# A change to a kernel

A Trainium2 kernel in raw Bass. Each change is traced through the code before it is run; then its result is given, and at the end why.

## The inputs

From the reference program:

~~~python
D_MODEL = 1024
BATCH = 1
SEQ = 512
DEPTH = 1
N_META = 16
MIX_WIDTH = D_MODEL
ATTN_WIDTH = MIX_WIDTH // 2
CONV_WIDTH = MIX_WIDTH - ATTN_WIDTH
HEAD_DIM = 64
N_ATTN_HEADS = ATTN_WIDTH // HEAD_DIM
Q_BLOCK = 128
CONV_K = 3
N_EXPERTS = 32
TOP_K = 4
D_FF = D_MODEL
SWIGLU_LIMIT = 7.0
SWIGLU_ALPHA = 1.702
MOE_BLOCK = 128
RMS_EPS = 1e-6
PROJ_WIDTH = 3 * ATTN_WIDTH + 3 * CONV_WIDTH
kernel_name = "hymba_stickbreak_shortconv_moe"
_drawn_inputs = setup_inputs
def setup_inputs(seed: int = 0) -> dict:
    key = jax.random.key(seed)
    ks = jax.random.split(key, 20)
    f32 = jnp.float32
    nrm = lambda k, s, sc: jax.random.normal(k, s, f32) * sc
    return {
        "x": nrm(ks[0], (BATCH, SEQ, D_MODEL), 1.0),
        "meta_tokens": nrm(ks[1], (N_META, D_MODEL), 1.0),
        "g_mix": 1.0 + nrm(ks[2], (DEPTH, D_MODEL), 0.02),
        "w_in": nrm(ks[3], (DEPTH, D_MODEL, PROJ_WIDTH), D_MODEL ** -0.5),
        "g_attn_out": 1.0 + nrm(ks[4], (DEPTH, ATTN_WIDTH), 0.02),
        "conv_w": nrm(ks[5], (DEPTH, CONV_K, CONV_WIDTH), CONV_K ** -0.5),
        "conv_b": nrm(ks[6], (DEPTH, CONV_WIDTH), 0.02),
        "g_conv_out": 1.0 + nrm(ks[7], (DEPTH, CONV_WIDTH), 0.02),
        "w_out": nrm(ks[8], (DEPTH, MIX_WIDTH, D_MODEL), MIX_WIDTH ** -0.5),
        "g_ffn": 1.0 + nrm(ks[9], (DEPTH, D_MODEL), 0.02),
        "w_router": nrm(ks[10], (DEPTH, D_MODEL, N_EXPERTS), D_MODEL ** -0.5),
        "b_router": nrm(ks[11], (DEPTH, N_EXPERTS), 0.01),
        "w_gu": nrm(ks[12], (DEPTH, N_EXPERTS, D_MODEL, 2 * D_FF), D_MODEL ** -0.5),
        "b_gu": nrm(ks[13], (DEPTH, N_EXPERTS, 2 * D_FF), 0.01),
        "w_down": nrm(ks[14], (DEPTH, N_EXPERTS, D_FF, D_MODEL), D_FF ** -0.5),
        "b_down": nrm(ks[15], (DEPTH, N_EXPERTS, D_MODEL), 0.01),
        "g_final": 1.0 + nrm(ks[16], (D_MODEL,), 0.02),
    }
def setup_inputs(seed=0):
    import zlib
    import numpy as np
    out = dict(_drawn_inputs(seed))
    spreads = {}
    factors = {'b_gu': 8.0, 'b_down': 8.0, 'g_final': 2.861}
    for name, (base, spread) in spreads.items():
        noise = np.random.default_rng([zlib.crc32(name.encode()), seed]).standard_normal(out[name].shape)
        drawn = base * np.exp(spread * noise) if base else spread * noise
        out[name] = __import__('jax').numpy.asarray(drawn.astype(out[name].dtype))
    for name, factor in factors.items():
        out[name] = (out[name] * factor).astype(out[name].dtype)
    return out
~~~

## The kernel

This version passes the check below. Parts that the changes do not touch are left out, as marked.

~~~python
from contextlib import ExitStack
import concourse.bass as bass
from concourse import mybir
F32 = mybir.dt.float32
F32R = mybir.dt.float32r
BF16 = mybir.dt.bfloat16
I32 = mybir.dt.int32
U32 = mybir.dt.uint32
ALU = mybir.AluOpType
ACT = mybir.ActivationFunctionType
AX = mybir.AxisListType
P = 128
D = 1024
KD = D // P
T = 512
NT = T // P
META = 16
TM = META + T
AW = 512
HEADS, HD = 8, 64
CW = 512
NC_ = AW // P
TAPS = 3
UT = T + TAPS - 1
E, TOPK = 32, 4
FF = 1024
NF = FF // P
EPS = 1e-6
LIMIT, ALPHA = 7.0, 1.702
SLOTS = 96
BLOCKS = -(-T // SLOTS)
EXTRA = T * TOPK // SLOTS
ITEMS = E + EXTRA + 3
KEYS = 24
assert EXTRA + 3 <= KEYS
SKIP = float(1 << 20)
GU_UNITS = 2 * KD
UNITS = GU_UNITS + NF
BY_ALL = range(UNITS)
BY_POOL = (3, 7, 11, 15, 20, 22)
BY_DVE = tuple(u for u in BY_ALL if u not in BY_POOL)
TURN_AFTER = 3
STAGES = 4
assert GU_UNITS % STAGES == 0 and UNITS % STAGES == 0
def through(by, it, u, skip=0):
    c = sum(1 for m in by if skip <= m <= u)
    return c if it is None else it * len(by) + (len(by) + c)
def free_again(it, u, skip=0):
    c = u - STAGES + 1 - skip
    if it is None:
        return c if c > 0 else None
    return it * UNITS + (UNITS + c)
def step_of(by, it, u):
    mine = [m for m in by if m < GU_UNITS]
    return 1 + (len(by) - len(mine) if it is None and u == mine[-1] else 0)
def build(nc, x, meta_tokens, g_mix, w_in, g_attn_out, conv_w, conv_b, g_conv_out, w_out, g_ffn,
          w_router, b_router, w_gu, b_gu, w_down, b_down, g_final, out):
    with ExitStack() as ctx:
        def sb(name, shape, dt=F32):
            return ctx.enter_context(nc.sbuf_tensor(name, shape, dt))
        def sem(name):
            return ctx.enter_context(nc.semaphore(name))
        ffn_rows = nc.dram_tensor("ffn_rows", [T, D], F32, kind="Internal").ap()
        choice_rows = nc.dram_tensor("choice_rows", [T * TOPK, D], F32, kind="Internal").ap()
        WIN_SLOTS = 3
        GROUP = KD * 512
        TEMPS = 2 * GROUP
        ROWS_AT = WIN_SLOTS * GROUP
        MIX = ROWS_AT + 3 * D + P
        HEADS_AT = MIX + KD * TM
        PAIR = 2 * FF
        LATE_AT = 12 * PAIR
        RING = LATE_AT + 3450
        ring = sb("ring", [P, RING])
        MISC = KD * T + NC_ * UT
        misc = sb("misc", [P, MISC])
        res = sb("res", [P, NT, D])
        def view(t, start, *shape, rows=P, dt=None):
            n = 1
            for s in shape:
                n *= s
            v = t[0:rows, start:start + n]
            if len(shape) == 2:
                v = v.rearrange("p (a b) -> p a b", b=shape[1])
            elif len(shape) == 3:
                v = v.rearrange("p (a b c) -> p a b c", b=shape[1], c=shape[2])
            return v
# ... lines 88 to 101 left out
        NA, NSP, NW = 2, 3, 3
# ... lines 103 to 121 left out
        LATE = at
# ... lines 123 to 150 left out
        before = sb("before", [P, P], BF16)
        ones_h = sb("ones_h", [P, P], BF16)
        vecT = sb("vecT", [P, 32])
        G_MIX, G_ATT, G_CONV, CONV_W, CONV_B = 0, 8, 12, 16, 28
# ... lines 155 to 178 left out
        row_tab = sb("row_tab", [SLOTS, ITEMS + 1], U32)
        row_idx = sb("row_idx", [SLOTS, 1], U32)
        banks = [ctx.enter_context(nc.psum_tensor(f"bank{i}", [P, 512], F32)) for i in range(8)]
# ... lines 182 to 191 left out
        const_step, glu_part, glu_read, row_moved, final_step = sem("const_step"), sem("glu_part"), sem("glu_read"), sem("row_moved"), sem("final_step")
        squares, sq_dve, rms_act = sem("squares"), sem("sq_dve"), sem("rms_act")
        xn_ready, xn_turned = sem("xn_ready"), sem("xn_turned")
        vec_turned, vec_ready, bgu_hi, bgu_ready = sem("vec_turned"), sem("vec_ready"), sem("bgu_hi"), sem("bgu_ready")
        w_hi, w_lo, w_used, proj_act, proj_dve = sem("w_hi"), sem("w_lo"), sem("w_used"), sem("proj_act"), sem("proj_dve")
        scaled_ready, hT_hi = sem("scaled_ready"), sem("hT_hi")
        hT_lo = [sem(f"hT_lo{i}") for i in range(2)]
# ... lines 199 to 209 left out
            sem("onehot_ready"), sem("idx_summed"), sem("idx_copied"), sem("idx_step"), sem("idx_ready"), sem("prep_step"))
        xs_in, xs_turned, xsT_hi, xsT_lo = sem("xs_in"), sem("xs_turned"), sem("xsT_hi"), sem("xsT_lo")
        hid_turned, hidT_hi, hidT_lo = sem("hid_turned"), sem("hidT_hi"), sem("hidT_lo")
        gate_ready, sig_done, hid_ready, sel_ready = (
            sem("gate_ready"), sem("sig_done"), sem("hid_ready"), sem("sel_ready"))
        ys_ready, y_out = sem("ys_ready"), sem("y_out")
        picked_in = [sem(f"picked_in{i}") for i in range(2 * NT)]
        final_in, final_sum, final_sq, final_rt, final_ready, stored = (
            sem("final_in"), sem("final_sum"), sem("final_sq"), sem("final_rt"), sem("final_ready"), sem("stored"))
        HALF_K, HALF_U = TM // 2, UT // 2 + 1
        def cols_of(kind, h):
            if kind == "k":
                return h * HALF_K, HALF_K
            return (0, HALF_U) if h == 0 else (HALF_U, UT - HALF_U)
        jobs = [("k", c, h) for c in range(NC_) for h in range(2)]
        jobs += [("q", c, 0) for c in range(NC_)]
        jobs += [("v", m, 0) for m in range(NT + 1)]
        HEAD_JOBS = len(jobs)
        jobs += [(kind, c, h) for kind in ("cx", "cc") for c in range(NC_) for h in range(2)]
        jobs += [("cb", c, 0) for c in range(NC_)]
        GROUP_OF = {"q": 0, "k": 1, "v": 2, "cb": 3, "cc": 4, "cx": 5}
        LOADS = ["k", "q", "v", "cx", "cc", "cb"]
        SLOT_OF = {kind: n for n, kind in enumerate(LOADS)}
        HEAD_UNITS = [(kind, c, kh) for kind in ("k", "q") for c in range(NC_) for kh in range(2)] + [("v", k, 0) for k in range(KD)]
        CONV_UNITS = [(kind, c, kh) for kind in ("cx", "cc", "cb") for c in range(NC_) for kh in range(2)]
        w_units = HEAD_UNITS + CONV_UNITS
        def jobs_of(t):
            kind, c, _ = w_units[t]
            return [n for n, j in enumerate(jobs) if j[0] == kind and (kind == "v" or j[1] == c)]
        def last_unit(n):
            return max(t for t in range(len(w_units)) if n in jobs_of(t))
        def bank_no(n):
            kind, c, h = jobs[n]
            return {"k": 2 * (c % 2) + h, "q": 4 + c % 2, "v": (0, 1, 2, 3, 6)[c] if kind == "v" else 0,
                    "cx": 4 + h, "cc": 4 + h, "cb": 4 + c % 2}[kind]
        def bank_holder(n):
            return max([m for m in range(n) if bank_no(m) == bank_no(n)], default=None)
        def job_bank(n):
            return banks[bank_no(n)]
        def evac_by_act(n):
            return (n < HEAD_JOBS and n % 2 == 0) or jobs[n][0] == "cx"
        def evac_wait(eng, n):
            by = [evac_by_act(m) for m in range(n + 1)]
            if by[n]:
                eng.wait_ge(proj_act, sum(by))
            else:
                eng.wait_ge(proj_dve, n + 1 - sum(by))
        def last_job(kind):
            return max(n for n, j in enumerate(jobs) if j[0] == kind)
        att_items = [(2 * c + hh, b) for c in range(HEADS // 2) for b in (3, 2, 1, 0, -1) for hh in range(2)]
        NI = len(att_items)
        LB = 4
        OB = 6
        H0 = len(HEAD_UNITS)
        unit_at = {3 * (m // 2) + 1 + m % 2: H0 + m for m in range(len(CONV_UNITS))}
        split_at = {step - 1: t for step, t in unit_at.items()}
        read_step = {}
        for step, t in unit_at.items():
            for n in jobs_of(t):
                read_step[n] = step + 1
        tap_step = {}
        for m in range(NC_):
            u_there = read_step[jobs.index(("cc", m, 1))]
            tap_step[u_there + 1] = [(0, m)]
            tap_step[u_there + 2] = [(1, m), (2, m)]
            assert u_there + 2 < read_step[jobs.index(("cb", m, 0))]
        assert max(read_step.values()) + 1 < NI
        def span(b):
            return (P * b, P) if b >= 0 else (0, META)
# ... lines 279 to 281 left out
        def _(sp_):
            def load_gu(e, g):
                src = w_gu[0, e, g * P:(g + 1) * P, :] if isinstance(e, int) else \
                    w_gu[0, bass.ds(e, 1), g * P:(g + 1) * P, :].rearrange("o r f -> (o r) f")
                sp_.dma_start(gu_pair[g], src.rearrange("p (s f) -> p s f", s=2)).then_inc(gu_in[g], 16)
            def load_dn(e, g, place=None, landed=None):
                src = w_down[0, e, 2 * g * P:2 * (g + 1) * P, :] if isinstance(e, int) else \
                    w_down[0, bass.ds(e, 1), 2 * g * P:2 * (g + 1) * P, :].rearrange("o r d -> (o r) d")
                sp_.dma_start(dn_pair[g] if place is None else place, src.rearrange("(f p) d -> p f d", p=P)).then_inc(dn_in[g] if landed is None else landed, 16)
            sp_.dma_start(meta_rows, meta_tokens[:, :]).then_inc(x_in[NT], 16)
            for i in range(NT):
                sp_.dma_start(res[:, i, :], x[0, i * P:(i + 1) * P, :]).then_inc(x_in[i], 16)
            for src, at_, n in ((g_mix[0], G_MIX, 8), (g_attn_out[0], G_ATT, 4), (g_conv_out[0], G_CONV, 4), (conv_b[0], CONV_B, 4)):
                sp_.dma_start(vec_rows[at_:at_ + n, :], src.rearrange("(a b) -> a b", b=P)).then_inc(vec_in, 16)
            sp_.dma_start(vec_rows[CONV_W:CONV_W + 12, :], conv_w[0].rearrange("t (a b) -> (t a) b", b=P)).then_inc(vec_in, 16)
            for n, kind in enumerate(LOADS):
# ... lines 298 to 301 left out
                if n == 1:
                    for r in range(2):
                        sp_.dma_start(bgu_rows[r * E:(r + 1) * E, :], b_gu[0]).then_inc(bgu_in, 16)
            sp_.wait_ge(w_used, len(w_units))
            sp_.dma_start(wo, w_out[0].rearrange("(k p) f -> p k f", p=P)).then_inc(wo_in, 16)
            sp_.wait_ge(nscaled, 2 * NC_)
# ... lines 308 to 332 left out
            with sp_.Fori(0, but_two) as it:
                e2 = sp_.value_load(item_e[0:1, bass.ds(it + 2, 1)], min_val=0, max_val=E - 1)
                e1 = sp_.value_load(item_e[0:1, bass.ds(it + 1, 1)], min_val=0, max_val=E - 1)
                for g in range(KD):
                    sp_.wait_ge(unit_used, it * UNITS + (UNITS + 2 * g + 2))
                    load_gu(e2, g)
                for g in range(NF // 2):
                    sp_.wait_ge(unit_used, it * UNITS + (UNITS + GU_UNITS + 2 * g + 2))
                    load_dn(e1, g)
            e1 = sp_.value_load(item_e[0:1, bass.ds(but_two + 1, 1)], min_val=0, max_val=E - 1)
            for g in range(NF // 2):
                sp_.wait_ge(unit_used, but_two * UNITS + (UNITS + 2 * g + 2))
                load_dn(e1, g, gu_pair[g], gu_in[g])
            full = sp_.value_load(trips[0:1, 0:1], min_val=E - 1, max_val=E - 1 + EXTRA)
            sp_.wait_ge(unit_used, through(BY_ALL, full, UNITS - 1, GU_UNITS))
            sp_.dma_start(g_final_b, g_final.rearrange("(a d) -> a d", a=1).to_broadcast([P, D])).then_inc(final_in, 16)
            sp_.wait_ge(y_out, full * 16 + 48)
            for i in range(NT):
                for half in range(2):
# ... lines 352 to 356 left out
            sp_.wait_ge(stored, 16 * NT)
        @block.tensor
        def _(pe):
            pe.wait_ge(ident_ready, 1)
            pe.wait_ge(vec_in, 5 * 16)
            pe.transpose(banks[4][:, 0:32], vec_rows[:, :], ident[0:32, 0:32]).then_inc(vec_turned, 1)
            for n in range(NT + 1):
                rows = META if n == 0 else P
                pe.wait_ge(xn_ready, n + 1)
                if n >= 2:
                    pe.wait_ge(scaled_ready, n - 1)
                src = xn[n % 2]
                for c in range(KD):
                    b = banks[2 * (n % 2) + c // 4]
                    mm = pe.transpose(b[:, (c % 4) * P:(c % 4) * P + rows], src[0:rows, c * P:(c + 1) * P], ident[0:rows, 0:rows])
                mm.then_inc(xn_turned, 1)
            pe.wait_ge(hT_lo[0], NT // 2 + 1)
            pe.wait_ge(hT_lo[1], NT // 2)
            def project(t):
                kind, c, kh = w_units[t]
                first, last = (c == 0, c == KD - 1) if kind == "v" else (kh == 0, kh == 1)
                pe.wait_ge(w_lo, t + 1)
                for n in jobs_of(t):
                    _, m, h = jobs[n]
                    b = job_bank(n)
                    if first:
                        held = bank_holder(n)
                        if held is not None:
                            evac_wait(pe, held)
                        elif bank_no(n) == 4:
                            pe.wait_ge(vec_ready, 1)
                    for r in range(1 if kind == "v" else 4):
                        if kind == "v":
                            k = c
                            lo, rows = (0, META) if m == 0 else (META + (m - 1) * P, P)
                            o = b[0:rows, :]
                        else:
                            k = 4 * kh + r
                            if kind == "k":
                                lo, cols = cols_of(kind, h)
                            elif kind in ("cx", "cc"):
                                lo, cols = cols_of(kind, h)
                                lo += TM - UT
                            else:
                                lo, cols = META, T
                            o = b[:, 0:cols]
                        for p_, (x_half, w_half) in enumerate(((0, 0), (1, 0), (0, 1))):
                            w = wpart[t % 2][w_half]
                            lhs, rhs = (hT[x_half][:, k, lo:lo + rows], w) if kind == "v" else \
                                (w[:, r * P:(r + 1) * P], hT[x_half][:, k, lo:lo + cols])
                            mm = pe.matmul(o, lhs, rhs, start=(first and r == 0 and p_ == 0),
                                           stop=(last and (kind == "v" or r == 3) and p_ == 2))
                mm.then_inc(w_used, 1)
            for t in range(len(HEAD_UNITS)):
                project(t)
            def width_norm(part):
                for c in range(NC_):
                    pe.wait_ge(nsq, part * NC_ + c + 1)
                    mm = pe.matmul(banks[4 + part][:, :], ones[:, :], sq[part][c], start=(c == 0), stop=(c == NC_ - 1))
                mm.then_inc(nsum, 1)
# ... lines 417 to 420 left out
            for s in range(NI + 4):
# ... lines 422 to 430 left out
                if 2 <= s < NI + 2:
# ... lines 432 to 434 left out
                    L = banks[i % LB]
# ... lines 436 to 469 left out
            def turn_row_tile(i):
                pe.wait_ge(row_ready, i + 1)
                if i >= 1:
                    pe.wait_ge(rowT_ready, 2 * i)
                for c in range(KD):
                    mm = pe.transpose(banks[4 + c // 4][:, (c % 4) * P:(c % 4 + 1) * P], rows2[i % 2][:, c * P:(c + 1) * P], ident[:, :])
                mm.then_inc(row_turned, 1)
            def router(i):
                pe.wait_ge(rowT_ready, 2 * (i + 1))
                if i == 0:
                    pe.wait_ge(late_in, 64)
                if i >= 1:
                    pe.wait_ge(route, i)
                for k in range(KD):
                    mm = pe.matmul(banks[6][:, 0:E], rowsT[i % 2][:, k, :], w_router_sb[:, k, :], start=(k == 0), stop=(k == KD - 1))
                mm.then_inc(logit_done, 1)
# ... lines 486 to 512 left out
            def sum_ids(n):
                pe.wait_ge(onehot_ready, n + 1)
                for m in range(NT):
                    mm = pe.matmul(banks[7][0:SLOTS, 504:508], onehot[:, m, :], ids[:, m, :], start=(m == 0), stop=(m == NT - 1))
                mm.then_inc(idx_summed, 1)
            def turn(src, turned):
                for c in range(KD):
                    mm = pe.transpose(banks[6 + c // 4][:, (c % 4) * SLOTS:(c % 4 + 1) * SLOTS], src[:, c * P:(c + 1) * P], ident[0:SLOTS, 0:SLOTS])
                mm.then_inc(turned, 1)
            def lower_ready(it, u, skip=0):
                by, done = (BY_POOL, lo_pool) if u in BY_POOL else (BY_DVE, lo_dve)
                pe.wait_ge(done, through(by, it, u, skip))
            def split_product(out_bank, lhs, k, s, q, start, stop):
                for n, (x_half, w_half) in enumerate(((0, 0), (0, 1), (1, 0))):
                    mm = pe.matmul(out_bank[0:SLOTS, :], lhs[:, x_half, k, :], stage[:, s, w_half, q * 512:(q + 1) * 512],
                                   start=(start and n == 0), stop=(stop and n == 2))
                return mm
            def gu_unit(it, u):
                k, s = u // 2, u % 2
                lower_ready(it, u)
                for q in range(2):
                    mm = split_product(banks[2 * s + q], xsT, k, u % STAGES, q, False, k == KD - 1)
                mm.then_inc(unit_used, step_of(BY_ALL, it, u))
            def gate_and_up_biases():
                for b in range(4):
                    pe.matmul(banks[b][0:SLOTS, :], sel[:, :], bgu[:, b * 512:(b + 1) * 512], start=True, stop=False)
            def down_units(it, skip=0):
                for v in range(NF):
                    u = GU_UNITS + v
                    lower_ready(it, u, skip)
                    for q in range(2):
                        mm = split_product(banks[4 + q], hidT, v, u % STAGES, q, v == 0, v == NF - 1)
                    mm.then_inc(unit_used, 1)
                    if v == TURN_AFTER and not skip:
                        pe.wait_ge(xs_in, it * 16 + 48)
                        turn(xs, xs_turned)
# ... lines 549 to 571 left out
            with pe.Fori(0, trip) as it:
# ... lines 573 to 578 left out
                for u in range(GU_UNITS):
# ... lines 580 to 582 left out
                    if u == 5:
                        pe.wait_ge(idx_copied, it + 3)
                        pe.wait_ge(hid_ready, it * 2 + 2)
                        turn(hid, hid_turned)
                pe.wait_ge(hidT_hi, it + 1)
                pe.wait_ge(hidT_lo, it + 1)
                pe.wait_ge(ys_ready, it + 1)
                down_units(it)
            pe.wait_ge(xsT_hi, trip + 2)
            pe.wait_ge(xsT_lo, trip + 2)
            pe.wait_ge(hid_ready, trip * 2 + 2)
            turn(hid, hid_turned)
            pe.wait_ge(glu_read, trip * 2 + 2)
            pe.wait_ge(gate_ready, trip * 2 + 2)
            for m in range(2 * NT):
                if m >= 4:
                    pe.wait_ge(base_ready, m - 3)
                pe.matmul(banks[m % 4][:, :], gates_T[:, m // 2, :], b_down_sb[:, (m % 2) * 512:(m % 2 + 1) * 512],
                          start=True, stop=True).then_inc(bias_done, 1)
            pe.wait_ge(hidT_hi, trip + 1)
            pe.wait_ge(hidT_lo, trip + 1)
            pe.wait_ge(ys_ready, trip + 1)
            down_units(trip, GU_UNITS)
        @block.scalar
        def _(act):
            def w_upper(t):
                kind, c, kh = w_units[t]
                act.wait_ge(win_in[SLOT_OF[kind]], 16)
                if t >= 2:
                    act.wait_ge(w_used, t - 1)
                w, dst = win[SLOT_OF[kind]], wpart[t % 2][0]
                if kind == "v":
                    ins = act.activation(dst, w[:, c, :], ACT.Copy)
                else:
                    ins = act.activation(dst.rearrange("p (a b) -> p a b", b=P), w[:, 4 * kh:4 * kh + 4, c * P:(c + 1) * P], ACT.Copy)
                ins.then_inc(w_hi, 1)
            act.wait_ge(eps_ready, 1)
            for n in range(NT + 1):
                act.wait_ge(x_in[NT if n == 0 else n - 1], 16)
                src = meta_rows if n == 0 else res[:, n - 1, :]
                rows = META if n == 0 else P
                if n >= 2:
                    act.wait_ge(squares, n - 1)
                act.activation(squared[n % 2][0:rows, :], src, ACT.Square, accum_out=ss[0:rows, n:n + 1]).then_inc(squares, 1)
                act.wait_ge(squares, n + 1)
                act.activation(rs[0:rows, n:n + 1], ss[0:rows, n:n + 1], ACT.Sqrt, scale=1.0 / D, bias=eps_t[0:rows, :]).then_inc(rms_act, 1)
            for n in range(NT + 1):
                lo, rows = (0, META) if n == 0 else (META + (n - 1) * P, P)
                act.wait_ge(scaled_ready, n + 1)
                act.activation(hT[0][:, :, lo:lo + rows], scaled[n % 2][:, :, 0:rows], ACT.Copy).then_inc(hT_hi, 1)
                if n == NT - 1:
                    w_upper(0)
                    w_upper(1)
            for t in range(2, len(HEAD_UNITS) + 2):
                if t < len(HEAD_UNITS):
                    w_upper(t)
                if t == len(HEAD_UNITS) // 2:
                    act.wait_ge(bgu_in, 32)
                    act.activation(bgu[0:2 * E, :], bgu_rows, ACT.Copy).then_inc(bgu_hi, 1)
                for n in range(HEAD_JOBS):
                    if evac_by_act(n) and last_unit(n) == t - 2:
                        kind, c, h = jobs[n]
                        b = job_bank(n)
                        act.wait_ge(w_used, t - 1)
                        if kind == "k":
# ... lines 648 to 683 left out
            def one_over_root(part):
                act.wait_ge(nsum, part + 1)
                act.activation(root[part], banks[4 + part][:, :], ACT.Ln, scale=1.0 / AW, bias=eps_t[:, :]).then_inc(nroot, 1)
                act.wait_ge(nroot, 2 * part + 1)
                act.activation(rstd[part], root[part], ACT.Exp, scale=-0.5).then_inc(nroot, 1)
# ... lines 689 to 714 left out
            def upper(it, u, skip=0):
                if u < GU_UNITS or skip:
                    m = u - skip
                    act.wait_ge(gu_in[m // 2], 16 if it is None else it * 16 + 32)
                    src = gu_pair[m // 2][:, m % 2, :]
                else:
                    act.wait_ge(dn_in[(u - GU_UNITS) // 2], it * 16 + 16)
                    src = dn_pair[(u - GU_UNITS) // 2][:, u % 2, :]
                free = free_again(it, u, skip)
                if free is not None:
                    act.wait_ge(unit_used, free)
                act.activation(stage[:, u % STAGES, 0, :], src, ACT.Copy).then_inc(hi_done, step_of(BY_ALL, it, u))
            def upper_turned(dst, done):
                for c in range(2):
                    ins = act.activation(dst[:, 0, 4 * c:4 * c + 4, :], banks[6 + c][:, 0:4 * SLOTS].rearrange("p (a b) -> p a b", b=SLOTS), ACT.Copy)
                ins.then_inc(done, 1)
            def sigmoid(n, q):
                act.wait_ge(gate_ready, n * 2 + (q + 1))
                act.activation(sig_t[:, q * 512:(q + 1) * 512], gate_t[:, q * 512:(q + 1) * 512], ACT.Sigmoid, scale=ALPHA).then_inc(sig_done, 1)
            def outputs_out(it):
                act.wait_ge(unit_used, it * UNITS + UNITS)
                act.wait_ge(y_out, it * 16 + 16)
                for c in range(2):
                    ins = act.activation(ys[:, 512 * c:512 * (c + 1)], banks[4 + c][0:SLOTS, :], ACT.Copy)
                ins.then_inc(ys_ready, 1)
            act.wait_ge(xs_turned, 1)
            upper_turned(xsT, xsT_hi)
# ... lines 742 to 750 left out
            with act.Fori(0, trip) as it:
                for u in range(UNITS):
# ... lines 753 to 755 left out
                    if u == 9:
                        act.wait_ge(hid_turned, it + 1)
                        act.wait_ge(unit_used, it * UNITS + UNITS)
                        upper_turned(hidT, hidT_hi)
                    if u in (20, 21):
# ... lines 761 to 763 left out
                    if u == GU_UNITS + TURN_AFTER + 4:
                        act.wait_ge(xs_turned, it + 3)
                        act.wait_ge(unit_used, it * UNITS + (UNITS + GU_UNITS))
                        upper_turned(xsT, xsT_hi)
            for u in range(GU_UNITS, UNITS):
                if u == GU_UNITS + 2:
                    outputs_out(trip)
                    act.wait_ge(hid_turned, trip + 1)
                    upper_turned(hidT, hidT_hi)
                upper(trip, u, GU_UNITS)
            act.wait_ge(unit_used, through(BY_ALL, trip, UNITS - 1, GU_UNITS))
            act.wait_ge(y_out, trip * 16 + 32)
            for c in range(2):
                ins = act.activation(ys[:, 512 * c:512 * (c + 1)], banks[4 + c][0:SLOTS, :], ACT.Copy)
            ins.then_inc(ys_ready, 1)
            for i in range(NT):
                act.wait_ge(final_sum, TOPK * (i + 1))
# ... lines 781 to 786 left out
        def _(v):
            v.memset(eps_t[:, :], EPS)
            v.memset(ss[:, :], 1.0).then_inc(eps_ready, 1)
            def scale_rows(n):
                src = meta_rows if n == 0 else res[:, n - 1, :]
                rows = META if n == 0 else P
                v.wait_ge(rms_act, n + 1)
                v.reciprocal(rs[0:rows, n:n + 1], rs[0:rows, n:n + 1]).then_inc(sq_dve, 1)
                v.wait_ge(sq_dve, n + 1)
                v.tensor_scalar(xn[n % 2][0:rows, :], src, rs[0:rows, n:n + 1], None, ALU.mult).then_inc(xn_ready, 1)
            def gain_rows(n):
                lo, rows = (0, META) if n == 0 else (META + (n - 1) * P, P)
                v.wait_ge(xn_turned, n + 1)
                if n >= 2:
                    v.wait_ge(hT_lo[n % 2], n // 2)
                for c in range(2):
                    src = banks[2 * (n % 2) + c][:, :].rearrange("p (a b) -> p a b", b=P)[:, :, 0:rows]
                    gain = vecT[:, G_MIX + 4 * c:G_MIX + 4 * c + 4].rearrange("p (a b) -> p a b", b=1).to_broadcast([P, 4, rows])
                    ins = v.tensor_tensor(scaled[n % 2][:, 4 * c:4 * c + 4, 0:rows], src, gain, ALU.mult)
                ins.then_inc(scaled_ready, 1)
            def input_lower(n):
                lo, rows = (0, META) if n == 0 else (META + (n - 1) * P, P)
                v.wait_ge(hT_hi, n + 1)
                v.tensor_tensor(hT[1][:, :, lo:lo + rows], scaled[n % 2][:, :, 0:rows], hT[0][:, :, lo:lo + rows].bitcast(F32), ALU.subtract).then_inc(hT_lo[0], 1)
            def w_lower(t):
                kind, c, kh = w_units[t]
                v.wait_ge(w_hi, t + 1)
                w, (hi, dst) = win[SLOT_OF[kind]], wpart[t % 2]
                if kind == "v":
                    ins = v.tensor_tensor(dst, w[:, c, :], hi.bitcast(F32), ALU.subtract)
                else:
                    ins = v.tensor_tensor(dst.rearrange("p (a b) -> p a b", b=P), w[:, 4 * kh:4 * kh + 4, c * P:(c + 1) * P],
                                          hi.bitcast(F32).rearrange("p (a b) -> p a b", b=P), ALU.subtract)
                ins.then_inc(w_lo, 1)
            scale_rows(0)
            v.wait_ge(vec_turned, 1)
            v.tensor_copy(vecT[:, :], banks[4][:, 0:32]).then_inc(vec_ready, 1)
            v.wait_ge(vec_ready, 1)
            for n in range(NT + 1):
                if n < NT:
                    scale_rows(n + 1)
                gain_rows(n)
                if n % 2 == 1:
                    input_lower(n - 1)
            w_lower(0)
            input_lower(NT)
            w_lower(1)
            def vec(col):
                return vecT[:, col:col + 1]
            steps = [0]
            def conv(ins):
                steps[0] += 1
                ins.then_inc(conv_step, 1)
            def read_out(n):
                kind, c, h = jobs[n]
                b = job_bank(n)
                v.wait_ge(w_used, last_unit(n) + 1)
                if kind == "k":
                    ins = v.tensor_copy(kT[:, c, h * HALF_K:(h + 1) * HALF_K], b[:, 0:HALF_K])
                elif kind == "q":
                    ins = v.tensor_scalar(qT[:, c, :], b[:, :], HD ** -0.5, None, ALU.mult)
                elif kind == "v":
                    rows = META if c == 0 else P
                    ins = v.tensor_copy(vN[0:rows, c, :], b[0:rows, :])
                elif kind == "cc":
                    lo, cols = cols_of(kind, h)
                    u = uT[:, c, lo:lo + cols]
                    evac_wait(v, jobs.index(("cx", c, h)))
                    ins = v.tensor_tensor(u, b[:, 0:cols], u, ALU.mult)
                else:
                    o = mixT[:, NC_ + c, :]
                    v.wait_ge(conv_step, TAPS * (c + 1))
                    ins = v.tensor_tensor(o, b[:, :], o, ALU.mult)
                ins.then_inc(proj_dve, 1)
            def conv_tap(tap, m):
                o = mixT[:, NC_ + m, :]
                if tap == 0:
                    evac_wait(v, jobs.index(("cc", m, 1)))
                    conv(v.tensor_scalar(o, uT[:, m, 0:T], vec(CONV_W + m), vec(CONV_B + m), ALU.mult, ALU.add))
                else:
                    v.wait_ge(conv_step, TAPS * m + tap)
                    conv(v.scalar_tensor_tensor(out=o, in0=uT[:, m, tap:tap + T], scalar=vec(CONV_W + 4 * tap + m),
                                                in1=o, op0=ALU.mult, op1=ALU.add))
            for t in range(2, len(HEAD_UNITS) + 2):
                if t < len(HEAD_UNITS):
                    w_lower(t)
                for n in range(HEAD_JOBS):
                    if not evac_by_act(n) and last_unit(n) == t - 2:
                        read_out(n)
            v.memset(bgu[2 * E:P, :].bitcast(F32), 0.0)
            v.wait_ge(bgu_hi, 1)
            v.tensor_tensor(bgu[E:2 * E, :], bgu_rows[E:2 * E, :], bgu[E:2 * E, :].bitcast(F32), ALU.subtract).then_inc(bgu_ready, 1)
            v.wait_ge(bgu_ready, 1)
            v.wait_ge(slots_ready, 1)
            v.wait_ge(rows_ready, 1)
            def width_norm(part):
                v.wait_ge(nroot, 2 * part + 2)
                for c in range(NC_):
                    o = mixT[:, c + (0 if part else NC_), :]
                    g = vec((G_ATT if part else G_CONV) + c)
                    v.scalar_tensor_tensor(out=o, in0=o, scalar=g, in1=rstd[part], op0=ALU.mult, op1=ALU.mult).then_inc(nscaled, 1)
# ... lines 888 to 927 left out
            def late(*shape, dt=None):
                nonlocal at_
                n = 1
                for q in shape:
                    n *= q
                r = view(ring, at_, *shape)
                at_ += n
                return r
            v.tensor_copy(item_all[:, 0:E], slot_no[:, 0:E]).then_inc(first_items, 1)
            v.memset(shift[:, 0:E], 0.0).then_inc(first_items, 1)
            v.memset(row_idx[:, :], int(SKIP)).then_inc(bufs_clear, 1)
            v.memset(row_tab[:, 0:1], int(SKIP)).then_inc(bufs_clear, 1)
            v.wait_ge(late_in, 64)
            for i in range(NT):
# ... lines 942 to 956 left out
            def step(ins):
                chain[0] += 1
                ins.then_inc(route, 1)
                v.wait_ge(route, chain[0])
# ... lines 961 to 992 left out
            def select_bias(number):
                v.tensor_scalar(sel[:, :], item_all[:, number].to_broadcast([P, SLOTS]), bgu_row[:, 0:1], None, ALU.is_equal).then_inc(sel_ready, 1)
            def prepare(n, number):
                e = n if isinstance(n, int) else v.value_load(item_e[0:1, number], min_val=0, max_val=E - 1)
                if not isinstance(n, int) or n > 0:
                    v.wait_ge(idx_summed, n)
                v.tensor_copy(ids[:, :, 3:4], choice[:, :, bass.ds(e, 1)]).then_inc(prep_step, 1)
                v.tensor_scalar(place_i[:, :].rearrange("p (a b) -> p a b", b=1), place[:, :, bass.ds(e, 1)], shift[:, number], None, ALU.add).then_inc(prep_step, 1)
                v.wait_ge(prep_step, n * 2 + 2)
                v.tensor_tensor(onehot[:, :, :], slot_no[:, :].rearrange("p (a s) -> p a s", a=1).to_broadcast([P, NT, SLOTS]),
                                place_i[:, :].rearrange("p (a b) -> p a b", b=1).to_broadcast([P, NT, SLOTS]), ALU.is_equal).then_inc(onehot_ready, 1)
            def indices(n, column):
                v.wait_ge(idx_summed, n + 1)
                v.tensor_copy(slot_f[:, :], banks[7][0:SLOTS, 504:508]).then_inc(idx_copied, 1)
                v.wait_ge(idx_copied, n + 1)
                v.tensor_scalar(slot_g[:, 0:1], slot_f[:, 2:3], -SKIP, SKIP, ALU.mult, ALU.add).then_inc(idx_step, 1)
                v.wait_ge(idx_step, n * 3 + 1)
                v.scalar_tensor_tensor(out=slot_g[:, 1:2], in0=slot_f[:, 0:1], scalar=slot_f[:, 1:2], in1=slot_g[:, 0:1], op0=ALU.add, op1=ALU.add).then_inc(idx_step, 1)
                v.wait_ge(idx_step, n * 3 + 2)
                v.tensor_tensor(row_tab[:, column], slot_g[:, 1:2], slot_f[:, 3:4], ALU.add).then_inc(idx_step, 1)
                if not isinstance(n, int) or n > 0:
                    v.wait_ge(xs_in, n * 16)
                v.tensor_scalar(tok_idx[:, :], slot_g[:, 1:2], 0.25, None, ALU.mult).then_inc(idx_ready, 1)
# ... lines 1016 to 1058 left out
            assert at_ <= RING
            def lower(it, u, skip=0):
                if u < GU_UNITS or skip:
                    m = u - skip
                    v.wait_ge(gu_in[m // 2], 16 if it is None else it * 16 + 32)
                    src = gu_pair[m // 2][:, m % 2, :]
                else:
                    v.wait_ge(dn_in[(u - GU_UNITS) // 2], it * 16 + 16)
                    src = dn_pair[(u - GU_UNITS) // 2][:, u % 2, :]
                v.wait_ge(hi_done, through(BY_ALL, it, u, skip))
                v.tensor_tensor(stage[:, u % STAGES, 1, :], src, stage[:, u % STAGES, 0, :].bitcast(F32), ALU.subtract).then_inc(lo_dve, step_of(BY_DVE, it, u))
            def lower_turned(dst, upper_done, n, done):
                v.wait_ge(upper_done, n + 1)
                for c in range(2):
                    ins = v.tensor_tensor(dst[:, 1, 4 * c:4 * c + 4, :], banks[6 + c][:, 0:4 * SLOTS].rearrange("p (a b) -> p a b", b=SLOTS),
                                          dst[:, 0, 4 * c:4 * c + 4, :].bitcast(F32), ALU.subtract)
                ins.then_inc(done, 1)
            def half(t, q):
                return t[:, q * 512:(q + 1) * 512]
            def read_gate_and_up(n, used, q):
                v.wait_ge(unit_used, used)
                if not isinstance(n, int):
                    v.wait_ge(hid_ready, n * 2)
                v.tensor_scalar(half(gate_t, q), banks[q][0:SLOTS, :], LIMIT, None, ALU.min).then_inc(gate_ready, 1)
                v.tensor_scalar(half(lin_t, q), banks[2 + q][0:SLOTS, :], LIMIT, -LIMIT, ALU.min, ALU.max).then_inc(glu_read, 1)
            def glu(n, q):
                v.wait_ge(gate_ready, n * 2 + (q + 1))
                v.wait_ge(glu_read, n * 2 + (q + 1))
                v.scalar_tensor_tensor(out=half(lin_t, q), in0=half(lin_t, q), scalar=1.0, in1=half(gate_t, q), op0=ALU.add, op1=ALU.mult).then_inc(glu_part, 1)
            def hidden(n, q):
                v.wait_ge(glu_part, n * 2 + (q + 1))
                v.wait_ge(sig_done, n * 2 + (q + 1))
                if not isinstance(n, int):
                    v.wait_ge(hid_turned, n)
                v.tensor_tensor(half(hid, q), half(lin_t, q), half(sig_t, q), ALU.mult).then_inc(hid_ready, 1)
# ... lines 1094 to 1119 left out
            with v.Fori(0, trip) as it:
                for u in range(UNITS):
                    if u in BY_DVE:
                        lower(it, u)
                    if u == 10:
                        v.wait_ge(y_out, it * 16 + 16)
                        v.wait_ge(idx_step, it * 3 + 3)
                        v.wait_ge(bufs_clear, 4)
                        v.tensor_copy(row_idx[:, :], row_tab[:, bass.ds(it, 1)]).then_inc(row_moved, 1)
                    if u == 4:
                        v.wait_ge(unit_used, it * UNITS + (UNITS + 1))
                        indices(it + 2, bass.ds(it + 3, 1))
                        select_bias(bass.ds(it + 2, 1))
# ... lines 1133 to 1136 left out
                    if u == 19:
                        for q in range(2):
                            read_gate_and_up(it + 1, it * UNITS + (UNITS + GU_UNITS), q)
                        for q in range(2):
                            glu(it + 1, q)
                    if u == 21:
                        for q in range(2):
                            hidden(it + 1, q)
                    if u == GU_UNITS + TURN_AFTER + 4:
                        lower_turned(xsT, xsT_hi, it + 2, xsT_lo)
            v.wait_ge(y_out, trip * 16 + 16)
            v.wait_ge(idx_step, trip * 3 + 3)
            v.tensor_copy(row_idx[:, :], row_tab[:, bass.ds(trip, 1)]).then_inc(row_moved, 1)
            lower_turned(hidT, hidT_hi, trip, hidT_lo)
            for m in range(2 * NT):
                v.wait_ge(bias_done, m + 1)
                o = res[:, m // 2, (m % 2) * 512:(m % 2 + 1) * 512]
                v.tensor_tensor(o, banks[m % 4][:, :], o, ALU.add).then_inc(base_ready, 1)
            for u in range(GU_UNITS, UNITS):
                if u in BY_DVE:
                    lower(trip, u, GU_UNITS)
            v.wait_ge(base_ready, 2 * NT)
            v.wait_ge(y_out, trip * 16 + 32)
            v.tensor_copy(row_idx[:, :], row_tab[:, bass.ds(trip + 1, 1)]).then_inc(row_moved, 1)
            def combine(i):
                for k in range(TOPK):
                    if k % 2 == 0:
                        v.wait_ge(picked_in[2 * i + k // 2], 16)
                    if k:
                        v.wait_ge(final_sum, TOPK * i + k)
                    v.scalar_tensor_tensor(out=res[:, i, :], in0=picked[i][:, k, :], scalar=gates[:, i, k:k + 1], in1=res[:, i, :],
                                           op0=ALU.mult, op1=ALU.add).then_inc(final_sum, 1)
            def finish(i):
                v.wait_ge(final_rt, i + 1)
                v.reciprocal(rs[:, i:i + 1], rs[:, i:i + 1]).then_inc(final_step, 1)
                v.wait_ge(final_step, i + 1)
                v.scalar_tensor_tensor(out=final_rows[i], in0=res[:, i, :], scalar=rs[:, i:i + 1], in1=g_final_b,
                                       op0=ALU.mult, op1=ALU.mult).then_inc(final_ready, 1)
# ... lines 1175 to 1181 left out
        def _(g):
            steps = [0]
            def step(ins):
                steps[0] += 1
                ins.then_inc(const_step, 1)
                g.wait_ge(const_step, steps[0])
            def triangle(t, compare, base, fill):
                return g.affine_select(out=t, in_=t, compare_op=compare, fill=fill, base=base, pattern=[[1, P]], channel_multiplier=-1)
# ... lines 1190 to 1212 left out
            for n in range(1, NT + 1, 2):
                lo = META + (n - 1) * P
                g.wait_ge(hT_hi, n + 1)
                g.tensor_tensor(hT[1][:, :, lo:lo + P], scaled[1], hT[0][:, :, lo:lo + P].bitcast(F32), ALU.subtract).then_inc(hT_lo[1], 1)
            g.wait_ge(masks_ready, 3)
            for s in range(NI + 2):
# ... lines 1219 to 1240 left out
            def gather(turned, ready):
                g.wait_ge(bufs_clear, 4)
                g.wait_ge(idx_ready, ready)
                g.wait_ge(xs_turned, turned)
                g.indirect_dma_start(xs, None, ffn_rows, bass.IndirectOffsetOnAxis(ap=tok_idx[:, 0:1], axis=0),
                                     bounds_check=last_token, oob_is_err=False).then_inc(xs_in, 16)
            def scatter(ready):
                g.wait_ge(bufs_clear, 4)
                g.wait_ge(ys_ready, ready)
                g.wait_ge(row_moved, ready)
                g.indirect_dma_start(choice_rows, bass.IndirectOffsetOnAxis(ap=row_idx[:, 0:1], axis=0), ys, None,
                                     bounds_check=last_row, oob_is_err=False).then_inc(y_out, 16)
            def lower(it, u, skip=0):
                if u < GU_UNITS or skip:
                    m = u - skip
                    g.wait_ge(gu_in[m // 2], 16 if it is None else it * 16 + 32)
                    src = gu_pair[m // 2][:, m % 2, :]
                else:
                    g.wait_ge(dn_in[(u - GU_UNITS) // 2], it * 16 + 16)
                    src = dn_pair[(u - GU_UNITS) // 2][:, u % 2, :]
                g.wait_ge(hi_done, through(BY_ALL, it, u, skip))
                g.tensor_tensor(stage[:, u % STAGES, 1, :], src, stage[:, u % STAGES, 0, :].bitcast(F32), ALU.subtract).then_inc(lo_pool, step_of(BY_POOL, it, u))
            one, two, three = (g.alloc_register(n) for n in ("one_more", "two_more", "three_more"))
            g.wait_ge(outp, 2 * NT)
# ... lines 1265 to 1272 left out
            g.indirect_dma_start(choice_rows, bass.IndirectOffsetOnAxis(ap=row_idx[:, 0:1], axis=0), ys, None,
                                 bounds_check=last_row, oob_is_err=False).then_inc(y_out, 16)
            for u in BY_POOL:
                if u < GU_UNITS:
# ... lines 1277 to 1299 left out
_INS = ['x', 'meta_tokens', 'g_mix', 'w_in', 'g_attn_out', 'conv_w', 'conv_b', 'g_conv_out', 'w_out', 'g_ffn',
        'w_router', 'b_router', 'w_gu', 'b_gu', 'w_down', 'b_down', 'g_final']
def kernel(**inputs):
# ... lines 1303 to 1308 left out
    for name in _INS:
        a = _np.ascontiguousarray(inputs[name])
        arrays[f"in_{name}_dram"] = a
        args.append(nc.dram_tensor(f"in_{name}_dram", a.shape, _mybir.dt.from_np(a.dtype), kind="ExternalInput").ap())
    args.append(nc.dram_tensor("out_dram", (1, T, D), F32, kind="ExternalOutput").ap())
# ... lines 1314 to 1317 left out
~~~

## The check

Each version is built for the chip and then run in the instruction-level simulator with its race detector on. The run must end, and the outputs must be finite and agree with the reference within bounds. A version can fail by a data race, a semaphore race, a deadlock, NaN or inf, wrong values, a read of memory that it has not written, or a refusal by the build. The simulator fills memory that was never written with NaN and refuses most reads of bytes that still belong to an earlier tile. The race detector takes semaphore waits and drains, with what follows from them, as order. Queue order serves between TensorE's matmuls and transposes, except in the row-tile case below; on another engine it does not order a compute instruction's write after an earlier compute instruction's read, whatever the distance. It also counts as data races, when nothing orders them, two engines on one PSUM bank and 32-partition quadrant, reads included; two matmuls from different row tiles of one tiling mode into one bank and quadrant; and two Pool instructions in which different Q7 cores both read or both write the same 16 partitions, the cores being counted from each operand's start partition. A wait on an engine's compute instruction covers its earlier compute instructions. Most reads of SBUF or PSUM bytes last written under another tensor's name are refused, padding included.

## Change 1, to the kernel above

~~~diff
--- before.py
+++ after.py
@@ -216,6 +216,7 @@
         picked_in = [sem(f"picked_in{i}") for i in range(2 * NT)]
         final_in, final_sum, final_sq, final_rt, final_ready, stored = (
             sem("final_in"), sem("final_sum"), sem("final_sq"), sem("final_rt"), sem("final_ready"), sem("stored"))
+        assert TM // 2 <= META + 2 * P
         HALF_K, HALF_U = TM // 2, UT // 2 + 1
         def cols_of(kind, h):
             if kind == "k":
@@ -262,7 +263,8 @@
         OB = 6
         H0 = len(HEAD_UNITS)
         unit_at = {3 * (m // 2) + 1 + m % 2: H0 + m for m in range(len(CONV_UNITS))}
-        split_at = {step - 1: t for step, t in unit_at.items()}
+        SPLIT_EARLY = H0 + 2
+        split_at = {step - 1: t for step, t in unit_at.items() if t >= SPLIT_EARLY}
         read_step = {}
         for step, t in unit_at.items():
             for n in jobs_of(t):
@@ -363,21 +365,24 @@
             for n in range(NT + 1):
                 rows = META if n == 0 else P
                 pe.wait_ge(xn_ready, n + 1)
+                if n == 0:
+                    pe.wait_ge(vec_ready, 1)
                 if n >= 2:
                     pe.wait_ge(scaled_ready, n - 1)
                 src = xn[n % 2]
                 for c in range(KD):
-                    b = banks[2 * (n % 2) + c // 4]
+                    b = banks[4 + 2 * (n % 2) + c // 4]
                     mm = pe.transpose(b[:, (c % 4) * P:(c % 4) * P + rows], src[0:rows, c * P:(c + 1) * P], ident[0:rows, 0:rows])
                 mm.then_inc(xn_turned, 1)
-            pe.wait_ge(hT_lo[0], NT // 2 + 1)
-            pe.wait_ge(hT_lo[1], NT // 2)
             def project(t):
                 kind, c, kh = w_units[t]
                 first, last = (c == 0, c == KD - 1) if kind == "v" else (kh == 0, kh == 1)
                 pe.wait_ge(w_lo, t + 1)
                 for n in jobs_of(t):
                     _, m, h = jobs[n]
+                    if t == 0:
+                        pe.wait_ge(hT_lo[0], NT // 2 + h)
+                        pe.wait_ge(hT_lo[1], NT // 2 - 1 + h)
                     b = job_bank(n)
                     if first:
                         held = bank_holder(n)
@@ -592,6 +597,10 @@
             pe.wait_ge(xsT_lo, trip + 2)
             pe.wait_ge(hid_ready, trip * 2 + 2)
             turn(hid, hid_turned)
+            pe.wait_ge(hidT_hi, trip + 1)
+            pe.wait_ge(hidT_lo, trip + 1)
+            pe.wait_ge(ys_ready, trip + 1)
+            down_units(trip, GU_UNITS)
             pe.wait_ge(glu_read, trip * 2 + 2)
             pe.wait_ge(gate_ready, trip * 2 + 2)
             for m in range(2 * NT):
@@ -599,10 +608,6 @@
                     pe.wait_ge(base_ready, m - 3)
                 pe.matmul(banks[m % 4][:, :], gates_T[:, m // 2, :], b_down_sb[:, (m % 2) * 512:(m % 2 + 1) * 512],
                           start=True, stop=True).then_inc(bias_done, 1)
-            pe.wait_ge(hidT_hi, trip + 1)
-            pe.wait_ge(hidT_lo, trip + 1)
-            pe.wait_ge(ys_ready, trip + 1)
-            down_units(trip, GU_UNITS)
         @block.scalar
         def _(act):
             def w_upper(t):
@@ -630,12 +635,10 @@
                 lo, rows = (0, META) if n == 0 else (META + (n - 1) * P, P)
                 act.wait_ge(scaled_ready, n + 1)
                 act.activation(hT[0][:, :, lo:lo + rows], scaled[n % 2][:, :, 0:rows], ACT.Copy).then_inc(hT_hi, 1)
-                if n == NT - 1:
-                    w_upper(0)
-                    w_upper(1)
+                if n in (2, 3):
+                    w_upper(n - 2)
             for t in range(2, len(HEAD_UNITS) + 2):
-                if t < len(HEAD_UNITS):
-                    w_upper(t)
+                w_upper(t)
                 if t == len(HEAD_UNITS) // 2:
                     act.wait_ge(bgu_in, 32)
                     act.activation(bgu[0:2 * E, :], bgu_rows, ACT.Copy).then_inc(bgu_hi, 1)
@@ -800,7 +803,7 @@
                 if n >= 2:
                     v.wait_ge(hT_lo[n % 2], n // 2)
                 for c in range(2):
-                    src = banks[2 * (n % 2) + c][:, :].rearrange("p (a b) -> p a b", b=P)[:, :, 0:rows]
+                    src = banks[4 + 2 * (n % 2) + c][:, :].rearrange("p (a b) -> p a b", b=P)[:, :, 0:rows]
                     gain = vecT[:, G_MIX + 4 * c:G_MIX + 4 * c + 4].rearrange("p (a b) -> p a b", b=1).to_broadcast([P, 4, rows])
                     ins = v.tensor_tensor(scaled[n % 2][:, 4 * c:4 * c + 4, 0:rows], src, gain, ALU.mult)
                 ins.then_inc(scaled_ready, 1)
@@ -828,7 +831,8 @@
                 gain_rows(n)
                 if n % 2 == 1:
                     input_lower(n - 1)
-            w_lower(0)
+                if n == 3:
+                    w_lower(0)
             input_lower(NT)
             w_lower(1)
             def vec(col):
@@ -868,8 +872,7 @@
                     conv(v.scalar_tensor_tensor(out=o, in0=uT[:, m, tap:tap + T], scalar=vec(CONV_W + 4 * tap + m),
                                                 in1=o, op0=ALU.mult, op1=ALU.add))
             for t in range(2, len(HEAD_UNITS) + 2):
-                if t < len(HEAD_UNITS):
-                    w_lower(t)
+                w_lower(t)
                 for n in range(HEAD_JOBS):
                     if not evac_by_act(n) and last_unit(n) == t - 2:
                         read_out(n)
@@ -1148,16 +1151,16 @@
             v.wait_ge(idx_step, trip * 3 + 3)
             v.tensor_copy(row_idx[:, :], row_tab[:, bass.ds(trip, 1)]).then_inc(row_moved, 1)
             lower_turned(hidT, hidT_hi, trip, hidT_lo)
+            for u in range(GU_UNITS, UNITS):
+                if u in BY_DVE:
+                    lower(trip, u, GU_UNITS)
+            v.wait_ge(y_out, trip * 16 + 32)
+            v.tensor_copy(row_idx[:, :], row_tab[:, bass.ds(trip + 1, 1)]).then_inc(row_moved, 1)
             for m in range(2 * NT):
                 v.wait_ge(bias_done, m + 1)
                 o = res[:, m // 2, (m % 2) * 512:(m % 2 + 1) * 512]
                 v.tensor_tensor(o, banks[m % 4][:, :], o, ALU.add).then_inc(base_ready, 1)
-            for u in range(GU_UNITS, UNITS):
-                if u in BY_DVE:
-                    lower(trip, u, GU_UNITS)
             v.wait_ge(base_ready, 2 * NT)
-            v.wait_ge(y_out, trip * 16 + 32)
-            v.tensor_copy(row_idx[:, :], row_tab[:, bass.ds(trip + 1, 1)]).then_inc(row_moved, 1)
             def combine(i):
                 for k in range(TOPK):
                     if k % 2 == 0:
~~~

### Trace

1. Hunks in order.
- New assert on TM // 2.
- `split_at` drops units t < H0 + 2.
- PE: `vec_ready` wait before the first row transpose; transposes move from banks 0-3 to 4-7; the two `hT_lo` waits go per job into unit 0.
- PE tail: the last `down_units` goes ahead of the eight bias matmuls.
- ACT: `w_upper(0)`, `w_upper(1)` follow n = 2 and n = 3; the head loop calls `w_upper(t)` without its guard.
- DVE: `gain_rows` reads banks 4-7; `w_lower(0)` comes after n = 3; the head loop is unguarded.
- DVE tail: lowers and the last `row_idx` copy precede the bias adds.

2. Assert: TM = 528, so 264 <= 16 + 256 = 272 holds.

3. Bank 4 at the start. PE writes `banks[4][:, 0:32]`, and DVE copies it out with `vec_ready`. PE now waits `vec_ready` 1 before transposing n = 0 into banks 4 and 5. Could that wait circle? DVE does `scale_rows(0)`, which needs only ACT's `rms_act`, then waits `vec_turned`, which PE raised earlier. No circle.

4. Banks over n: 0 gives 4,5; 1 gives 6,7; 2 gives 4,5; 3 gives 6,7; 4 gives 4,5. At n = 2 PE waits `scaled_ready` 1, meaning `gain_rows(0)` has read 4,5; n = 3 waits 2; n = 4 waits 3. `gain_rows` uses the same formula `4 + 2 * (n % 2) + c`, with c in 0..1 matching c // 4. Writer and reader agree.

5. Who takes banks 4-7 next? The q jobs use 4 and 5 and the v job m = 4 uses 6; bank 5 and bank 6 have no holder there, so `project` waits for nothing on them. Is the last DVE read ordered? Unit 0, h = 1 waits `hT_lo[0]` 2 + 1 = 3 and `hT_lo[1]` 2. The third `hT_lo[0]` increment is `input_lower(4)`, after `hT_hi` 5, after `scaled_ready` 5, so every `gain_rows` is done. Units 8 and up come later on PE, which starts and finishes matmuls in program order according to the Trainium skill. Closed. Bank 7's later users come after that too.

6. Does h = 0 of unit 0 read finished columns? It waits `hT_lo[0]` >= 2 (n = 0 and 2: columns 0-15 and 144-271) and `hT_lo[1]` >= 1 (n = 1: columns 16-143). It reads 0-263. Each lower follows its `hT_hi`, so the upper half is covered as well. ACT, DVE and Pool may be writing columns 272-527 meanwhile, which are disjoint bytes. h = 1 reads 264-527 after all five. Unit 0 is the only unit needing the wait, since later units follow it on PE. Its banks 0 and 1 no longer hold transposes, so a start there needs no holder.

7. Early splits, ACT against DVE. ACT: hT 0, 1, 2, `w_upper(0)` (`w_hi` 1), hT 3, `w_upper(1)` (`w_hi` 2), hT 4. DVE: n = 3 runs `scale_rows(4)`, `gain_rows(3)`, `input_lower(2)` and `w_lower(0)` on `w_hi` 1; then `gain_rows(4)`, `input_lower(4)`, `w_lower(1)` on `w_hi` 2. ACT's `w_upper(0)` needs `win_in[0]`, the first window load; hT 3 needs `scaled_ready` 4, which DVE raises ahead of `w_lower(0)`. `w_lo` counts 1, then 2, in unit order. No cycle is visible. The placement of `wpart` and the guards around the window loads are left out; in the earlier order `w_upper(0)` already ran ahead of the n = 4 rows.

8. Head loop end: H0 = 16 + 8 = 24, so t runs 2..25, with 24 = ("cx", 0, 0) and 25 = ("cx", 0, 1). `split_at` keeps t >= 26, so no unit is split twice or missed: 24 and 25 moved, 26..47 remain. Their readers `unit_at` stay at steps 1 and 2. The loops that consult `split_at` are left out; steps are already sparse (1, 2, 4, 5), so they must test membership.

9. Is `wpart` free? `w_upper(24)` waits `w_used` 23, so unit 22, the last reader of `wpart[0]`, is done. `w_upper(25)` waits 24, covering unit 23. `w_lower` follows through `w_hi` 25 and 26. For t = 25, PE's unit 23 needs `w_lo` 24, raised at DVE's t = 23. Unit 16 needs the k banks evacuated: k c = 3 ends at unit 7 and leaves at t = 9. Could moving the split ahead of the v read-outs block them? Those need only `w_used` 24, and the new split needs that plus the cx load, whose guard is left out; it refills a window and was needed at step 0 before. Project(24) still waits for the q holder of bank 4 through `evac_wait`.

10. Tail on PE: after `turn(hid)` it waits `hidT_hi`, `hidT_lo`, `ys_ready` trip + 1, then runs eight down units into banks 4 and 5. ACT does uppers 16 and 17, then `outputs_out(trip)`, then hidT's upper half; these need `unit_used` trip*24 + 24, `y_out` trip*16 + 16 and `hid_turned` trip + 1, all raised before. DVE does hidT's lower half, then lowers 16-19, 21, 23. Stage reuse for u = 20 waits `unit_used` trip*24 + 25, from the first down unit, which needs no bias add. The order moved alike on both engines, so neither waits on the other's later part.

11. DVE then waits `y_out` trip*16 + 32. That scatter needs `ys_ready` trip + 1 and `row_moved` for column trip, copied before the lowers. Neither depends on `bias_done`. Pool's tail is partly left out. The second copy still follows the completed scatter, and column trip + 1 was written by indices(trip), covered by `idx_step` trip*3 + 3.

12. Bias matmuls into banks 0-3 keep `glu_read` and `gate_ready` trip*2 + 2, and m >= 4 waits `base_ready` m - 3, freeing bank m % 4. ACT's last read of banks 4 and 5 may run beside them, in different banks. `combine` still follows `base_ready` 8.

13. What did the old order cover? The last `unit_used` used to come after the bias matmuls, and the last `row_moved` after `base_ready` 8. Now SP's `g_final_b` load and the picked-row loads, behind `unit_used` and `y_out` full*16 + 48, can run while PE still reads `gates_T` and `b_down_sb`. Do they share bytes? Those views are left out. RING ends with a separate late part of 3450 words at 12 * PAIR, while picked (4 * 4096 words) would fill the eight gu pairs exactly; overlap is possible but not shown. `res` is not written by these loads.

14. Weighing: bank rotation, column coverage, split counts and tail waits all close. The riskiest new access is the late bias read of `b_down_sb` and `gates_T` beside SP's final loads, which no printed wait orders; it is safe provided the buffers are disjoint, and the ring's layout points that way. Next is h = 0 reading a partly filled hT, closed by `pe.wait_ge(hT_lo[0], NT // 2 + h)`. The forecast is a pass, with a data race as the remaining risk.

Verdict before the run: it passes the check (chance of passing: 82 in 100).

### Result

The version passed the check.

## Why change 1 passed

A near version failed with a data race:

~~~text
PsumBankConflict: PSUM bank conflict (core 0): PE WRITE(bank0) and the earlier DVE READ(bank0) both use PSUM bank 0, partitions 0-31, and nothing orders them: the earlier instruction is DVE instruction #25 and engine PE is only synchronized with DVE instructions through #24.
Prior Instruction I-3354 : DVE TensorTensor wait:S[hT_lo0]>=2 out=[dt.float32@ring_set+15488:[[28026, 128], [1, 512]]] in=[dt.float32@bank0_set:[[512, 128], [1, 512]], dt.float32@vecT_set:[[32, 128], [1, 4], [0, 128]]] op=AluOpType.mult 
[cut]
~~~

From that version to this one:

~~~diff
--- before.py
+++ after.py
@@ -366,9 +366,11 @@
                 rows = META if n == 0 else P
                 pe.wait_ge(xn_ready, n + 1)
+                if n == 0:
+                    pe.wait_ge(vec_ready, 1)
                 if n >= 2:
                     pe.wait_ge(scaled_ready, n - 1)
                 src = xn[n % 2]
                 for c in range(KD):
-                    b = banks[2 * (n % 2) + c // 4]
+                    b = banks[4 + 2 * (n % 2) + c // 4]
                     mm = pe.transpose(b[:, (c % 4) * P:(c % 4) * P + rows], src[0:rows, c * P:(c + 1) * P], ident[0:rows, 0:rows])
                 mm.then_inc(xn_turned, 1)
@@ -802,5 +804,5 @@
                     v.wait_ge(hT_lo[n % 2], n // 2)
                 for c in range(2):
-                    src = banks[2 * (n % 2) + c][:, :].rearrange("p (a b) -> p a b", b=P)[:, :, 0:rows]
+                    src = banks[4 + 2 * (n % 2) + c][:, :].rearrange("p (a b) -> p a b", b=P)[:, :, 0:rows]
                     gain = vecT[:, G_MIX + 4 * c:G_MIX + 4 * c + 4].rearrange("p (a b) -> p a b", b=1).to_broadcast([P, 4, rows])
                     ins = v.tensor_tensor(scaled[n % 2][:, 4 * c:4 * c + 4, 0:rows], src, gain, ALU.mult)
~~~

The place most likely to break is unit 0, half h = 0, which now starts before the last row tile is finished. It waits `pe.wait_ge(hT_lo[0], NT // 2 + h)`, so 2, and 1 on `hT_lo[1]`. `gain_rows(4)` on DVE comes after that and may still be reading its PSUM tile. The job's bank is 0 (`2 * (c % 2) + h`), so the transposes must not lie there. `banks[4 + 2 * (n % 2) + c // 4]` and the matching read in `gain_rows` keep them in 4 to 7, which the k units never touch.

The near version lacked those lines, so n = 4 used banks 0 and 1. Its message names the pair: a PE write of bank 0 against a DVE TensorTensor waiting `S[hT_lo0]>=2`, which is `gain_rows(4)`, c = 0. Counting the printed DVE instructions, `w_lower(0)` is #24 and this read #25, so `w_lo` 1 orders PE through #24 exactly.

The rule is in the message and in the Trainium skill's PSUM page: two engines on one bank and quadrant need an order. The passing kernel waited `hT_lo[0]` 3 before any projection. Banks 4 to 6 are reused only after h = 1 has waited 3, and `pe.wait_ge(vec_ready, 1)` orders the first transpose after the `vecT` copy from bank 4.

On a chip. No chip run of this version is shown, and a pass in the simulator leaves that open.

The trace in hindsight. The forecast was right. Steps 4, 5 and 6 decided it: the rotation in banks 4 to 7, the third `hT_lo[0]` increment lying behind every `gain_rows`, and banks 0 and 1 holding no transposes. Step 14 left this bank separation out of its ranking, though step 6 had closed it. Recounted: columns 0-271 cover 0-263; units 24 and 25 moved and 26 to 47 remain; `unit_used` trip*24 + 25 frees stage 0 for u = 20. Step 13 rested on left-out views; the pass settles that the detector found no race between the late bias reads and the final loads. Steps 7, 8, 9 and 11 leaned on unprinted window guards, `split_at` readers and Pool's tail, which the same run met without a fault.

To carry over. When a matmul is let start before a producer loop ends, check that its PSUM bank is not one that another engine still reads for the later iterations, besides checking that its input columns are ready.
